# A change to a kernel

A Trainium2 kernel in raw Bass. Each change is traced through the code before it is run; then its result is given, and at the end why.

## The inputs

From the reference program:

~~~python
D_MODEL = 1024
BATCH = 1
SEQ = 256
DEPTH = 2
HEAD_DIM = 64
BLOCK = 128
SWA_Q_HEADS = 8
SWA_KV_HEADS = 2
SWA_GROUP = SWA_Q_HEADS // SWA_KV_HEADS
SWA_WINDOW = 128
SB_HEADS = 8
ROPE_THETA = 10000.0
SWA_WIDTH = SWA_Q_HEADS * HEAD_DIM
SWA_KV_WIDTH = SWA_KV_HEADS * HEAD_DIM
SB_WIDTH = SB_HEADS * HEAD_DIM
N_BRANCHES = 2
OFF_K_SWA = SWA_WIDTH
OFF_V_SWA = OFF_K_SWA + SWA_KV_WIDTH
OFF_Q_SB = OFF_V_SWA + SWA_KV_WIDTH
OFF_K_SB = OFF_Q_SB + SB_WIDTH
OFF_V_SB = OFF_K_SB + SB_WIDTH
OFF_GATE_SWA = OFF_V_SB + SB_WIDTH
OFF_GATE_SB = OFF_GATE_SWA + D_MODEL
IN_COLS = OFF_GATE_SB + D_MODEL
IN_SPLITS = (OFF_K_SWA, OFF_V_SWA, OFF_Q_SB, OFF_K_SB, OFF_V_SB, OFF_GATE_SWA, OFF_GATE_SB)
PEER_HEADS = 8
PEER_NKEYS = 128
PEER_EXPERTS = PEER_NKEYS * PEER_NKEYS
PEER_TOPK = 16
PEER_QDIM = 256
PEER_HALF = PEER_QDIM // 2
PEER_CHUNK = 128
N_MOD = 6
NORM_EPS = 1e-6
NEG_INF = -1e30
kernel_name = "hybrid_swa_stickbreak_peer_adaln"
_drawn_inputs = setup_inputs
def setup_inputs(seed: int = 0) -> dict:
    key = jax.random.key(seed)
    ks = jax.random.split(key, 20)
    f32 = jnp.float32
    d = D_MODEL
    x = jax.random.normal(ks[0], (BATCH, SEQ, d), f32)
    c = jax.random.normal(ks[1], (BATCH, d), f32)
    offsets = jax.random.randint(ks[2], (BATCH, 1), 0, 512, dtype=jnp.int32)
    positions = (offsets + jnp.arange(SEQ, dtype=jnp.int32)[None, :]).astype(jnp.int32)
    ada_w = jax.random.normal(ks[3], (DEPTH, d, N_MOD * d), f32) * d ** -0.5
    ada_b = jax.random.normal(ks[4], (DEPTH, N_MOD * d), f32) * 0.02
    norm1_g = 1.0 + 0.02 * jax.random.normal(ks[5], (DEPTH, d), f32)
    w_in = jax.random.normal(ks[6], (DEPTH, d, IN_COLS), f32) * d ** -0.5
    swa_sinks = jax.random.normal(ks[7], (DEPTH, SWA_Q_HEADS), f32) * 0.5
    w_branch_swa = jax.random.normal(ks[8], (DEPTH, SWA_WIDTH, d), f32) * SWA_WIDTH ** -0.5
    w_branch_sb = jax.random.normal(ks[9], (DEPTH, SB_WIDTH, d), f32) * SB_WIDTH ** -0.5
    w_out = jax.random.normal(ks[10], (DEPTH, d, d), f32) * d ** -0.5
    norm2_g = 1.0 + 0.02 * jax.random.normal(ks[11], (DEPTH, d), f32)
    peer_wq = jax.random.normal(ks[12], (DEPTH, d, PEER_HEADS * PEER_QDIM), f32) * d ** -0.5
    peer_subkeys = jax.random.normal(ks[13], (DEPTH, PEER_HEADS, 2, PEER_NKEYS, PEER_HALF), f32) * PEER_HALF ** -0.5
    peer_u = jax.random.normal(ks[14], (DEPTH, PEER_EXPERTS, d), f32) * d ** -0.5
    peer_v = jax.random.normal(ks[15], (DEPTH, PEER_EXPERTS, d), f32) * PEER_HEADS ** -0.5
    final_g = 1.0 + 0.02 * jax.random.normal(ks[16], (d,), f32)
    return {"x": x, "c": c, "positions": positions, "ada_w": ada_w, "ada_b": ada_b,
            "norm1_g": norm1_g, "w_in": w_in, "swa_sinks": swa_sinks,
            "w_branch_swa": w_branch_swa, "w_branch_sb": w_branch_sb, "w_out": w_out,
            "norm2_g": norm2_g, "peer_wq": peer_wq, "peer_subkeys": peer_subkeys,
            "peer_u": peer_u, "peer_v": peer_v, "final_g": final_g}
def setup_inputs(seed=0):
    import zlib
    import numpy as np
    out = dict(_drawn_inputs(seed))
    spreads = {}
    factors = {'swa_sinks': 5.8, 'final_g': 2.815}
    for name, (base, spread) in spreads.items():
        noise = np.random.default_rng([zlib.crc32(name.encode()), seed]).standard_normal(out[name].shape)
        drawn = base * np.exp(spread * noise) if base else spread * noise
        out[name] = __import__('jax').numpy.asarray(drawn.astype(out[name].dtype))
    for name, factor in factors.items():
        out[name] = (out[name] * factor).astype(out[name].dtype)
    return out
~~~

## The kernel

This version passes the check below. Parts that the changes do not touch are left out, as marked.

~~~python
from contextlib import ExitStack
import numpy as np
import concourse.bass as bass
# ... lines 4 to 9 stand in the diff
ALU = mybir.AluOpType
AX = mybir.AxisListType
P = 128
D = 1024
KD = D // P
T = 256
TT = T // P
HD = 64
CH = KD * P
RAW = 4
W = 4
AHEAD = 3
N_QK, N_V, N_PAD, N_G, N_BR, N_OUT, N_WQ, N_U, N_VV = 13, 5, 2, 16, 8, 8, 16, 128, 128
# ... lines 23 to 29 stand in the diff
M_G = M_PAD + N_PAD
M_BR = M_G + N_G
M_OUT = M_BR + N_BR
M_WQ = M_OUT + N_OUT
M_U = M_WQ + N_WQ
M_VV = M_U + N_U
assert SPLITS % RAW == 0 and M_G % W == 0 and M_U % W == 0
E_QKVG = 0
E_WQ = E_QKVG + N_QK + N_V + N_G
E_SK = E_WQ + N_WQ
E_U = E_SK + 8
EVACS = E_U + N_U // 2
assert EVACS % 2 == 0
# ... lines 43 to 48 stand in the diff
UNITS = 16
C_ID, C_TRI, C_ROT = 0, 128, 256
C_SWB = 384
C_SBM = C_SWB + 384
C_ONE = C_SBM + P
C_IOTA = C_SBM + T
C_MISC = C_IOTA + 128
NCONST = C_MISC + 4
B_QK = 0
B_VT = B_QK + 13 * T
B_GT = B_VT + TT * 640
B_Y = B_GT + 16 * T
B_MG = B_Y + KD * T
# ... lines 62 to 67 stand in the diff
B_SKV = B_QP + 16 * T
# ... lines 69 to 76 stand in the diff
K_IDX = K_RECS + 16 * 64
K_PREC = K_IDX + 768
K_PEQ = K_PREC + 64
# ... lines 80 to 86 stand in the diff
TWO_PI_2 = float(np.float32(2 * np.pi - TWO_PI_1) // 2 ** -19 * 2 ** -19)
TWO_PI_3 = float(2 * np.pi - TWO_PI_1 - TWO_PI_2)
PI_DOWN = 3.1415925
ROUND = 12582912.0
def constants():
# ... lines 92 to 104 left out
    half = HD // 2
# ... lines 106 to 110 left out
def build(nc, depth, consts, stream, ada, subkeys, params, xT, cT, pos, final_g, outT):
    with ExitStack() as ctx:
        def sb(name, shape, dt=F32):
            return ctx.enter_context(nc.sbuf_tensor(name, shape, dt))
        def sem(name):
            return ctx.enter_context(nc.semaphore(name))
        big = sb("big", [P, 2 * HB])
        raw = sb("raw", [P, RAW, CH])
        wsp = sb("wsp", [P, W, 2, CH], F32R)
        hs = sb("hs", [P, 2, KD * T], F32R)
        x = sb("x", [P, KD * T])
# ... lines 122 to 132 stand in the diff
        modn = sb("modn", [P, N_ADA1])
        gs = sb("gs", [P, 2 * KD])
        fg = sb("fg", [P, KD])
        st = sb("st", [P, 4, 16])
        acc = ctx.enter_context(nc.psum_tensor("acc", [P, 2, 512], F32))
        pg = ctx.enter_context(nc.psum_tensor("pg", [P, 2, 512], F32))
        yac = ctx.enter_context(nc.psum_tensor("yac", [P, 4, 512], F32))
# ... lines 140 to 148 stand in the diff
        chunk_done = sem("chunk_done")
        acc_free = sem("acc_free")
        pg_free = sem("pg_free")
        cact_ready = sem("cact_ready")
# ... lines 153 to 176 left out
        decode_done = sem("decode_done")
        gexp_in = sem("gexp_in")
# ... lines 179 to 187 stand in the diff
        alo_done = sem("alo_done")
        ytok_taken = sem("ytok_taken")
# ... lines 190 to 196 left out
        def col(base, n=1):
            return big[:, base:base + n]
        ident = con[:, C_ID:C_ID + P]
        tri = con[:, C_TRI:C_TRI + P]
        ones = con[:, C_ONE:C_ONE + P]
        rot = con[:, C_ROT:C_ROT + P]
        iota = con[:, C_IOTA:C_IOTA + P]
        iota16 = con[:, C_IOTA:C_IOTA + 16]
        invf = con[:, C_MISC:C_MISC + 1]
        eps = con[:, C_MISC + 1:C_MISC + 2]
# ... lines 207 to 214 stand in the diff
            return col(B_VT + t * 640, 640)
        def att(u, b):
            return col(B_AT + ((u % RU) * 4 + b) * 384, 384)
        def top(base, n):
            return col(B_TK + base, n)
        def half_of(h):
            return big[:, h * HB:(h + 1) * HB]
        class Steps:
            def __init__(self, eng, s):
                self.eng, self.s, self.n = eng, s, 0
            def mark(self, ins):
                self.n += 1
                ins.then_inc(self.s, 1)
            def join(self):
                self.eng.wait_ge(self.s, self.n)
            def link(self, ins):
                self.mark(ins)
                self.join()
            def clear(self):
                if self.n:
                    self.join()
                    self.eng.sem_clear(self.s)
                    self.n = 0
        def nth(L, per_layer, k, i=0, per=0):
            return L * per_layer + i * per + k
        def raw_landed(eng, L, n, i=0):
            eng.wait_ge(landed[n % RAW], nth(L, SPLITS // RAW * 16, (n // RAW + 1) * 16, i, 16))
        def act_high(act, L, m, i=0):
            raw_landed(act, L, m, i)
            act.wait_ge(chunk_done, nth(L, SPLITS, m + 1, i, 4))
            n = P if M_PAD <= m < M_G and isinstance(i, int) else CH
            nc.scalar.activation(wsp[:, m % W, 0, 0:n], raw[:, m % RAW, 0:n],
                                 ACT.Copy).then_inc(hi_done, 1)
        def dve_low(dve, L, m, i=0):
            dve.wait_ge(hi_done, nth(L, SPLITS, m + 1, i, 4))
            n = P if M_PAD <= m < M_G and isinstance(i, int) else CH
            nc.vector.tensor_tensor(wsp[:, m % W, 1, 0:n], raw[:, m % RAW, 0:n],
                                    wsp[:, m % W, 0, 0:n].bitcast(F32),
                                    ALU.subtract).then_inc(split_done, 1)
        def chunk_split(pe, L, m, i=0):
            pe.wait_ge(split_done, nth(L, SPLITS, m + 1, i, 4))
        def chunk_used(eng, L, m, i=0):
            eng.wait_ge(chunk_done, nth(L, SPLITS, W + m + 1, i, 4))
        TERMS = ((0, 1), (1, 0), (0, 0))
        def product(pe, out, m, k0=0, k1=KD):
            mm = None
            for k in range(k0, k1):
                for n, (a, b) in enumerate(TERMS):
                    mm = pe.matmul(out, wsp[:, m % W, a, k * P:(k + 1) * P], hs[:, b, k * T:(k + 1) * T],
# ... lines 264 to 267 left out
        def _(sp):
            sp.dma_start(con[:, :], consts).then_inc(inputs_in, 16)
            sp.dma_start(x[:, :], xT).then_inc(inputs_in, 16)
# ... lines 271 to 290 stand in the diff
                sp.wait_ge(xT_taken, nth(L, 4, 4))
                sp.dma_start(par[:, :], params[bass.ds(L, 1), :, :].rearrange("a p c -> p (a c)")).then_inc(
                    params_in, 16)
# ... lines 294 to 313 stand in the diff
        @block.tensor
        def _(pe):
            pe.sem_inc(chunk_done, W)
            pe.sem_inc(ada_used, 2)
            pe.sem_inc(g_done, 2)
            def ssq(n, count):
                pe.wait_ge(sq_done, count)
                for k in range(KD):
# ... lines 322 to 359 stand in the diff
                    pe.wait_ge(rope_done, nth(L, 5, 5))
                if u >= 2:
                    pe.wait_ge(d1_done, nth(L, UNITS, u - 1))
                if u < 8:
                    b, q, k = HD * (u // 4), qk(u % 4), qk(12)
                    pe.matmul(out[:, 0:P], q[b:b + HD, 0:P], k[b:b + HD, 0:P], start=True, stop=True)
                    mm = pe.matmul(out[:, P:384], q[b:b + HD, P:T], k[b:b + HD, 0:T], start=True, stop=True)
                else:
# ... lines 368 to 370 left out
                    mm = pe.matmul(out[:, T:384], k[b:b + HD, P:T], q[b:b + HD, P:T], start=True, stop=True)
                mm.then_inc(sc_done, 1)
# ... lines 373 to 378 stand in the diff
                    pe.wait_ge(d3_done, nth(L, 8, u - 9))
                if u < 8:
                    for j in range(3):
                        mm = pe.transpose(out[:, j * P:(j + 1) * P], att(u, 1)[:, j * P:(j + 1) * P], ident)
                else:
# ... lines 384 to 386 left out
                    mm = pe.matmul(out[:, T:384], tri, s[:, T:384], start=True, stop=True, skip_group_check=True)
                mm.then_inc(b_done, 1)
            def head_values(L, u):
# ... lines 390 to 400 left out
                pe.matmul(out[:, 0:T], vtok(0)[:, vc:vc + HD], w[:, 0:T], start=True, stop=False,
                          skip_group_check=True)
                pe.matmul(out[:, P:T], vtok(1)[:, vc:vc + HD], w[:, T:384], start=False, stop=True,
# ... lines 404 to 418 stand in the diff
                e = E_U + (half * HALF + c) // 2
                for a in range(2):
                    if gates:
                        gate_matrices(L, 0, c + a, i)
                    if a == 0:
                        pe.wait_ge(acc_free, nth(L, EVACS, e + 1, i, 2))
                    chunk_split(pe, L, m + a, i)
                    product(pe, acc[:, e % 2, a * T:(a + 1) * T], m + a).then_inc(chunk_done, 1)
            def value_chunk(L, half, c, i, start=False, stop=False):
                m = M_VV + half * HALF + c
                if c % 2 == 0:
                    pe.wait_ge(alo_done, nth(L, HALF, (half * HALF + c) // 2 + 1, i, 2))
                chunk_split(pe, L, m, i)
                for t in range(TT):
                    for n, (a, b) in enumerate(TERMS):
                        for w in range(2):
                            mm = pe.matmul(yac[:, 2 * t + w, :], hs[:, b, c * T + t * P:c * T + (t + 1) * P],
                                           wsp[:, m % W, a, w * 512:(w + 1) * 512],
                                           start=(start and n == 0), stop=(stop and n == 2),
                                           skip_group_check=True)
# ... lines 439 to 447 stand in the diff
                with pe.Fori(0, 3, 1) as i:
                    pe.wait_ge(src_done, nth(L, 4 * KD, KD))
                    for c in range(4):
# ... lines 451 to 463 stand in the diff
                    if s < UNITS:
                        head_scores(L, s)
                    if 2 <= s < UNITS + 2:
# ... lines 467 to 472 stand in the diff
                        chunk_split(pe, L, M_BR + c, i)
# ... lines 474 to 490 stand in the diff
                    pe.wait_ge(acc_free, nth(L, EVACS, E_SK + e + 1 if e > 1 else E_SK + 2))
                    for n in range(4):
                        mm = pe.matmul(acc[:, e % 2, n * P:(n + 1) * P],
                                       col(B_QP + (4 * q + n) * T + t * P, P),
                                       col(B_SUB + (4 * q + n) * P, P), start=True, stop=True)
# ... lines 496 to 503 stand in the diff
                    for n in range(3):
                        mm = pe.transpose(pg[:, t, n * P:(n + 1) * P], top(K_IDX + n * T + t * P, P), ident)
                mm.then_inc(selT_done, 1)
# ... lines 507 to 522 left out
                for g in range(4):
                    out = acc[:, g, :] if g < 2 else pg[:, g - 2, :]
                    for k in range(2):
                        for t in range(TT):
                            mm = pe.transpose(out[:, k * T + t * P:k * T + (t + 1) * P],
                                              col(t * D + (2 * g + k) * P, P), ident)
                    mm.then_inc(yT_done, 1)
            ssq(2, 2 * depth + 1)
        @block.scalar
        def _(act):
            a = Steps(act, act_step)
            act.sem_inc(acc_free, 2)
            nc_act = nc.scalar
            def rms(count):
                nc_act.activation(col(B_SQ, KD * T), x[:, :], ACT.Square).then_inc(sq_done, 1)
# ... lines 538 to 547 left out
            def store_mod(e, i=0):
                if e < N_ADA2:
                    nc_act.activation(mod[:, bass.ds(nth(i, 4, N_ADA1 + e), 1)], acc[:, e % 2, T:T + 1], ACT.Copy)
            def store(L, m, e, dst, i=0):
                chunk_used(act, L, m, i)
                store_mod(e, i)
                nc_act.activation(dst, acc[:, e % 2, 0:T], ACT.Copy).then_inc(acc_free, 1)
# ... lines 555 to 568 left out
            def head_a2(L, u):
                if u < 8:
                    act.wait_ge(b_done, nth(L, UNITS, u + 1))
                    nc_act.activation(att(u, 2), yac[:, u % 2, 0:384], ACT.Copy).then_inc(a2_done, 1)
                else:
                    act.wait_ge(d3_done, nth(L, 8, u - 8 + 1))
                    nc_act.activation(att(u, 1), att(u, 3), ACT.Exp).then_inc(a2_done, 1)
            def gelu_pair(L, half, c, i):
# ... lines 577 to 579 left out
                nc_act.activation(half_of(half)[:, bass.ds(nth(i, 4 * T, c * T), 2 * T)],
                                  acc[:, e % 2, :], ACT.Gelu).then_inc(acc_free, 1)
            def a_high(L, half, q, i):
# ... lines 583 to 585 left out
                nc_act.activation(hs[:, 0, q % 2 * 2 * T:(q % 2 + 1) * 2 * T],
                                  half_of(half)[:, bass.ds(nth(i, 4 * T, 2 * q * T), 2 * T)],
                                  ACT.Copy).then_inc(ahi_done, 1)
            act.wait_ge(inputs_in, 80)
            nc_act.activation(cact[:, KD:2 * KD], cact[:, 0:KD], ACT.Silu).then_inc(cact_ready, 1)
            act.wait_ge(angle_done, 1)
            nc_act.activation(sinT[:, :], qk(0), ACT.Sin)
            nc_act.activation(cosT[:, :], qk(1), ACT.Sin).then_inc(rope_table, 1)
            with act.Fori(0, depth, 1) as L:
# ... lines 595 to 601 left out
                with act.Fori(0, 3, 1) as i:
                    for c in range(4):
                        act_high(act, L, M_QK + c + AHEAD, i)
                        store(L, M_QK + c, E_QKVG + c, big[:, bass.ds(nth(i, 4 * T, B_QK + c * T), T)], i)
# ... lines 606 to 618 stand in the diff
                for s in range(UNITS + 5):
                    if s < N_G:
# ... lines 621 to 627 left out
                for k in range(KD):
# ... lines 629 to 631 left out
                    nc_act.activation(hs[:, 0, k * T:(k + 1) * T], col(B_Y + k * T, T),
                                      ACT.Copy).then_inc(src_hi, 1)
                act.wait_ge(acc_free, nth(L, EVACS, E_WQ + 2))
                nc_act.activation(col(B_GT, 16 * T), col(B_GT, 16 * T), ACT.Sigmoid).then_inc(sig_done, 1)
# ... lines 636 to 640 left out
                for k in range(KD):
                    act.wait_ge(pg_free, nth(L, N_BR + N_OUT, 2 + k + 1))
                    nc_act.activation(hs[:, 0, k * T:(k + 1) * T], col(B_MG + k * T, T),
                                      ACT.Copy).then_inc(src_hi, 1)
# ... lines 645 to 700 left out
        def _(dve):
# ... lines 702 to 743 left out
            def head_d2(L, u):
                dve.wait_ge(a1_done, nth(L, UNITS, u + 1))
                s = st[:, u % 4, :]
                if u < 8:
# ... lines 748 to 751 left out
                    v.tensor_scalar(p[:, P:384], p[:, P:384], s[:, 11:12], None,
                                    ALU.mult).then_inc(d2_done, 1)
                else:
                    d.link(v.scalar_tensor_tensor(att(u, 2), att(u, 0), 0.0, att(u, 1), ALU.max, ALU.add))
                    masked(att(u, 3), att(u, 2)).then_inc(d2_done, 1)
            def head_d3(L, u):
                dve.wait_ge(b_done, nth(L, UNITS, u + 1))
                v.tensor_tensor(att(u, 3), att(u, 0), yac[:, u % 2, 0:384], ALU.subtract).then_inc(d3_done, 1)
            def head_d4(L, u):
                dve.wait_ge(a2_done, nth(L, UNITS, u + 1))
                masked(att(u, 2), att(u, 1)).then_inc(d4_done, 1)
            def head_out(L, u):
# ... lines 764 to 766 left out
                v.tensor_copy(col(B_Y + c * T, T)[b:b + HD, :],
                              yac[b:b + HD, 2 + u % 2, 0:T]).then_inc(y_taken, 1)
# ... lines 769 to 779 left out
            def pair_topk(L, i):
                cand = top(K_CAND, 256)
                shape = [P, 16, 16]
# ... lines 783 to 786 left out
                top16(cand, top(K_CCUT, 256), top(K_BEST8, 16), pos_)
                d.mark(v.tensor_copy(big[:, bass.ds(nth(i, 16, B_TK + K_BEST), 16)], top(K_BEST8, 16)))
                d.mark(v.tensor_scalar(top(K_REC + 32, 16).bitcast(U32), pos_, 4, None, ALU.logical_shift_right))
# ... lines 790 to 807 stand in the diff
                    :, :, bass.ds(nth(i, 2 * GT, (g - back) * GT), GT)]
                v.tensor_tensor(dst, dst, pg[:, g, :].rearrange("p (t j) -> p j t", t=GT),
                                ALU.mult).then_inc(mul_done, 1)
            def chunks_and_gates(L, m, half, i, first=False, last=False, values=False):
                for g in range(2):
                    nh, ng, ni = (1, 0, 0) if last and g == 1 else (half, g + 1, i)
                    build_next = not (last and g == 1 and half == 1)
                    if values and not (last and g == 1):
# ... lines 816 to 829 stand in the diff
                v.tensor_tensor(hs[:, 1, s], half_of(half)[:, bass.ds(nth(i, 4 * T, 2 * q * T), 2 * T)],
                                hs[:, 0, s].bitcast(F32), ALU.subtract).then_inc(alo_done, 1)
# ... lines 832 to 841 left out
            d.link(v.tensor_scalar(turns, cang, np.pi, -2 * np.pi, ALU.is_gt, ALU.mult))
            d.link(v.tensor_tensor(cang, cang, turns, ALU.add))
            v.tensor_scalar(cang, cang, PI_DOWN, -PI_DOWN, ALU.min, ALU.max)
# ... lines 845 to 850 stand in the diff
            with dve.Fori(0, depth, 1) as L:
                dve.wait_ge(params_in, nth(L, 32, 32))
                d.link(v.tensor_tensor(mod[:, 0:N_ADA1], modn[:, :], par[:, 0:N_ADA1], ALU.add))
                v.scalar_tensor_tensor(gs[:, 0:KD], mod[:, 8:16], 1.0, par[:, 48:56],
                                       ALU.add, ALU.mult).then_inc(mod_ready, 1)
# ... lines 856 to 862 left out
                        dve_low(dve, L, c + AHEAD, i)
                for m in range(12, M_G):
# ... lines 865 to 870 stand in the diff
                    if 1 <= s < UNITS + 1:
                        head_d1(L, s - 1)
# ... lines 873 to 881 left out
                dve.wait_ge(acc_free, nth(L, EVACS, E_WQ + 2))
# ... lines 883 to 886 left out
                with dve.Fori(0, N_BR // 4, 1) as i:
                    dve.wait_ge(sig_done, nth(L, 1, 1))
                    for c in range(4):
# ... lines 890 to 895 left out
                        v.tensor_tensor(big[:, bass.ds(nth(i, 4 * T, B_MG + c * T), T)], ga, gb,
                                        ALU.add).then_inc(pg_free, 1)
                    d.clear()
                source_low(L, 2, B_MG)
                with dve.Fori(0, N_OUT // 4, 1) as i:
                    for c in range(4):
# ... lines 902 to 904 left out
                        v.scalar_tensor_tensor(xc, pg[:, c % 2, 0:T], mod[:, bass.ds(nth(i, 4, 16 + c), 1)],
                                               xc, ALU.mult, ALU.add).then_inc(pg_free, 1)
                normalised(1, nth(L, 2, 2))
                source_low(L, 3, B_H)
# ... lines 909 to 914 stand in the diff
                    for c in range(4):
                        dve_low(dve, L, M_U + c + AHEAD, i)
                        if c == 1:
                            subkey_topk(L, i)
# ... lines 919 to 926 stand in the diff
                                ALU.subtract).then_inc(gexp_in, 1)
                dve.wait_ge(gexp_done, nth(L, 1, 1))
                d.link(v.tensor_reduce(top(K_SUM, 16), e3, AX.X, ALU.add))
                d.link(v.reciprocal(top(K_SUM + 16, 16), top(K_SUM, 16)))
                dve.wait_ge(decode_done, nth(L, UNITS, UNITS))
                v.tensor_tensor(top(K_IDX + 512, 256).rearrange("p (u r) -> p u r", r=16), e3,
                                top(K_SUM + 16, 16).unsqueeze(2).to_broadcast([P, 16, 16]),
                                ALU.mult).then_inc(gates_ready, 1)
                dve.wait_ge(selT_done, nth(L, 1, 1))
# ... lines 936 to 951 stand in the diff
                with dve.Fori(1, ITERS - 1, 1) as i:
                    chunks_and_gates(L, M_U + HALF, 0, i)
                    d.clear()
# ... lines 955 to 974 left out
                for t in range(TT):
                    ins = v.tensor_copy(col(t * D, D), yac[:, 2 * t:2 * t + 2, :])
                ins.then_inc(ytok_taken, 1)
                for g in range(4):
                    out = acc[:, g, :] if g < 2 else pg[:, g - 2, :]
                    dve.wait_ge(yT_done, nth(L, 4, g + 1))
                    for k in (2 * g, 2 * g + 1):
                        xc = x[:, k * T:(k + 1) * T]
                        ins = v.scalar_tensor_tensor(xc, out[:, k % 2 * T:(k % 2 + 1) * T],
                                                     mod[:, 40 + k:41 + k], xc, ALU.mult, ALU.add)
                    ins.then_inc(xT_taken, 1)
                d.clear()
            normalised(2, 2 * depth + 1)
        @block.gpsimd
# ... lines 989 to 995 stand in the diff
                    s.link(g.tensor_copy(rec, big[:, bass.ds(nth(i, 64, B_TK + K_RECS), 64)]))
                    eq = top(K_PEQ, 256).rearrange("p (r a) -> p r a", a=16)
                    shape = [P, 16, 16]
                    for p in range(2):
# ... lines 1000 to 1004 left out
                        for n in (8, 4, 2):
                            s.link(g.tensor_tensor(eq[:, :, 0:n], eq[:, :, 0:n], eq[:, :, n:2 * n], ALU.add))
                        s.link(g.tensor_tensor(top(K_PRES + 16 * p, 16).unsqueeze(2), eq[:, :, 0:1], eq[:, :, 1:2],
                                               ALU.add))
# ... lines 1009 to 1026 stand in the diff
    return w.reshape(depth, KD, P, cols // P, P).transpose(0, 3, 2, 1, 4).reshape(depth, cols // P, P, CH)
def kernel(x, c, positions, ada_w, ada_b, norm1_g, w_in, swa_sinks, w_branch_swa, w_branch_sb,
           w_out, norm2_g, peer_wq, peer_subkeys, peer_u, peer_v, final_g):
# ... lines 1030 to 1051 left out
    ada = np.zeros((depth * N_ADA + N_ADA1, P, CH), f32)
    ada[:depth * N_ADA] = to_stream(ada_w).reshape(-1, P, CH)
    whole = np.zeros((depth * SPLITS + RAW, P, CH), f32)
    stream = whole[:depth * SPLITS].reshape(depth, SPLITS, P, CH)
# ... lines 1056 to 1081 left out
~~~

## The check

Each version is built for the chip and then run in the instruction-level simulator with its race detector on. The run must end, and the outputs must be finite and agree with the reference within bounds. A version can fail by a data race, a semaphore race, a deadlock, NaN or inf, wrong values, a read of memory that it has not written, or a refusal by the build. The simulator fills memory that was never written with NaN and refuses most reads of bytes that still belong to an earlier tile.

## Change 1, to the kernel above

~~~diff
--- before.py
+++ after.py
@@ -4,6 +4,7 @@
 from concourse import mybir
 F32 = mybir.dt.float32
 F32R = mybir.dt.float32r
+BF16 = mybir.dt.bfloat16
 I32 = mybir.dt.int32
 U32 = mybir.dt.uint32
 ACT = mybir.ActivationFunctionType
@@ -23,7 +24,7 @@
 SPLITS = N_QK + N_V + N_PAD + N_G + N_BR + N_OUT + N_WQ + N_U + N_VV
 N_ADA, N_ADA1 = 48, 16
 N_ADA2 = N_ADA - N_ADA1
-ADA_LOADS = (N_ADA2 // 2 + N_ADA1, N_ADA2 // 2)
+SA = 4
 M_QK = 0
 M_V = M_QK + N_QK
 M_PAD = M_V + N_V
@@ -43,6 +44,7 @@
 HALF = 64
 GT = 8
 GS = GT // 2
+GP = 3
 NG = T // GT
 ITERS = HALF // 4
 LAST_HEAD = [5, 6, 7, 8, 10, 12, 14, 16]
@@ -62,6 +64,7 @@
 B_AT = B_MG + KD * T
 RU = 8
 B_SQ = B_GT
+B_GT2 = B_GT + 8 * T
 B_H = B_Y
 HB = HALF * T
 B_QP = HB
@@ -69,8 +72,8 @@
 B_TK = B_SKV + 16 * 256
 B_SUB = 2 * HB - 16 * P
 B_RSTD = B_SUB - T
-B_ADA = B_RSTD - 2 * CH
-B_ADA0 = B_ADA - N_ADA1 * CH
+B_ADA = B_RSTD - SA * CH
+B_RES = B_ADA - 2 * 2 * P
 K_CUR, K_CUT, K_VAL, K_CAND, K_CCUT, K_REC, K_BEST8, K_POS = 0, 256, 512, 544, 800, 1056, 1120, 1136
 K_BEST = 1152
 K_RECS = K_BEST + 256
@@ -80,7 +83,7 @@
 K_PRES = K_PEQ + 256
 K_EXP = K_PRES + 32
 K_SUM = K_EXP + 256
-assert B_H + KD * T <= B_ADA0 and B_AT + RU * 4 * 384 <= B_ADA and B_TK + K_SUM + 32 <= B_ADA
+assert B_MG + 14 * CH <= B_RES and B_SQ + KD * T <= B_GT2 and B_AT + RU * 4 * 384 <= B_RES and B_TK + K_SUM + 32 <= B_RSTD
 NEG = -1e30
 LOWEST = -3.0e38
 TWO_PI_1 = 6.28125
@@ -122,11 +125,13 @@
         con = sb("con", [P, NCONST])
         cosT = sb("cosT", [P, T])
         sinT = sb("sinT", [P, T])
-        selT = sb("selT", [P, 2, T])
-        selg = sb("selg", [P, 2, T], F32R)
-        selc = sb("selc", [P, 2, GS])
-        ohi = sb("ohi", [P, 2, GS, P], F32R)
-        ohj = sb("ohj", [P, 2, 2, GT, HALF], F32R)
+        selT = sb("selT", [P, 2, T], BF16)
+        selg = sb("selg", [P, GP, T], BF16)
+        gres = sb("gres", [P, T])
+        iota8 = sb("iota8", [P, P, GT], BF16)
+        ohi = sb("ohi", [P, 2, P, GT], BF16)
+        eqj = sb("eqj", [P, HALF, GT], BF16)
+        ohj = sb("ohj", [P, 2, GP, HALF, GT], BF16)
         cact = sb("cact", [P, 2 * KD])
         par = sb("par", [P, 72])
         mod = sb("mod", [P, 48])
@@ -140,9 +145,13 @@
         inputs_in = sem("inputs_in")
         landed = [sem(f"landed{s}") for s in range(RAW)]
         params_in = sem("params_in")
-        first_ada_in = sem("first_ada_in")
+        first_ada_in = [sem(f"first_ada_in{n}") for n in range(4)]
+        first_ada_sums = sem("first_ada_sums")
         first_ada_done = sem("first_ada_done")
-        ada_in = [sem(f"ada_in{g}") for g in range(2)]
+        ada_in = [sem(f"ada_in{g}") for g in range(SA)]
+        ada_ready = sem("ada_ready")
+        vT_done = sem("vT_done")
+        vtok_ready = sem("vtok_ready")
         ada_used = sem("ada_used")
         hi_done = sem("hi_done")
         split_done = sem("split_done")
@@ -179,9 +188,7 @@
         gexp_done = sem("gexp_done")
         gates_ready = sem("gates_ready")
         selT_done = sem("selT_done")
-        sel_ready = sem("sel_ready")
-        ohi_done = sem("ohi_done")
-        ohj_done = sem("ohj_done")
+        oh_done = sem("oh_done")
         g_done = sem("g_done")
         mul_done = sem("mul_done")
         ahi_done = sem("ahi_done")
@@ -207,8 +214,10 @@
         one = con[:, C_MISC + 2:C_MISC + 3]
         rstd = col(B_RSTD, T)
         sinks = par[:, 64:72]
-        def adab(g):
-            return col(B_ADA + g * CH, CH)
+        def adab(g, n=CH):
+            return col(B_ADA + g * CH, n)
+        def ada_first(a):
+            return col(B_MG + a * CH if a < 14 else B_GT2 + (a - 14) * CH, CH)
         def qk(c):
             return col(B_QK + c * T, T)
         def vtok(t):
@@ -271,20 +280,18 @@
             sp.dma_start(cact[:, 0:KD], cT).then_inc(inputs_in, 16)
             sp.dma_start(cosT[:, :].bitcast(I32), pos).then_inc(inputs_in, 16)
             sp.dma_start(fg[:, :], final_g).then_inc(inputs_in, 16)
-            def load(n, L=0, i=0):
-                src = stream[bass.ds(nth(L, SPLITS, n, i, 4), 1), :, :]
+            def load(n, L, i, per):
+                src = stream[bass.ds(nth(L, SPLITS, n, i, per), 1), :, :]
                 sp.dma_start(raw[:, n % RAW, :], src.rearrange("a p c -> p (a c)")).then_inc(landed[n % RAW], 16)
             def load_ada(L, a, i=0, per=0):
-                g = a % 2
+                sp.wait_ge(ada_ready, nth(L, N_ADA, a + 1, i, per))
                 src = ada[bass.ds(nth(L, N_ADA, N_ADA1 + a, i, per), 1), :, :]
-                sp.dma_start(adab(g), src.rearrange("a p c -> p (a c)")).then_inc(ada_in[g], 16)
-            def steps(L, n, i=0):
-                for c in range(4):
-                    sp.wait_ge(split_done, nth(L, SPLITS, n + c - RAW + 1, i, 4))
-                    load(n + c, L, i)
-                    yield c
+                sp.dma_start(adab(a % SA), src.rearrange("a p c -> p (a c)")).then_inc(ada_in[a % SA], 16)
+            def load_next(L, n, i=0, per=4):
+                sp.wait_ge(split_done, nth(L, SPLITS, n - RAW + 1, i, per))
+                load(n, L, i, per)
             for a in range(N_ADA1):
-                sp.dma_start(col(B_ADA0 + a * CH, CH), ada[a, :, :]).then_inc(first_ada_in, 16)
+                sp.dma_start(ada_first(a), ada[a, :, :]).then_inc(first_ada_in[a // 4], 16)
             for n in range(RAW):
                 sp.dma_start(raw[:, n, :], stream[n, :, :]).then_inc(landed[n], 16)
             with sp.Fori(0, depth, 1) as L:
@@ -294,20 +301,17 @@
                 sp.dma_start(col(B_SUB, 2 * CH), subkeys[bass.ds(L, 1), :, :].rearrange("a p c -> p (a c)")).then_inc(
                     params_in, 16)
                 with sp.Fori(0, N_ADA2 // 4, 1) as i:
-                    for c in steps(L, RAW, i):
-                        sp.wait_ge(ada_used, nth(L, N_ADA, c + 1, i, 4))
+                    for c in range(4):
+                        load_next(L, RAW + c, i)
                         load_ada(L, c, i, 4)
-                with sp.Fori(0, (M_U - RAW - N_ADA2) // 4, 1) as i:
-                    for c in steps(L, RAW + N_ADA2, i):
-                        pass
-                with sp.Fori(0, ITERS, 1) as i:
-                    for c in steps(L, M_U, i):
-                        pass
-                    sp.wait_ge(ada_used, nth(L, N_ADA, 2 + N_ADA2, i, 1))
-                    load_ada(L, N_ADA2, i, 1)
-                with sp.Fori(0, (SPLITS + RAW - M_U - HALF) // 4, 1) as i:
-                    for c in steps(L, M_U + HALF, i):
-                        pass
+                with sp.Fori(0, N_ADA1 // 4, 1) as i:
+                    for c in range(8):
+                        load_next(L, RAW + N_ADA2 + c, i, 8)
+                        if c % 2 == 0:
+                            load_ada(L, N_ADA2 + c // 2, i, 4)
+                with sp.Fori(0, (SPLITS - 2 * N_ADA2) // 4, 1) as i:
+                    for c in range(4):
+                        load_next(L, RAW + 2 * N_ADA2 + c, i)
             sp.wait_ge(out_ready, KD)
             sp.dma_start(outT, col(B_H, KD * T)).then_inc(out_stored, 16)
             sp.wait_ge(out_stored, 16)
@@ -322,38 +326,36 @@
                     mm = pe.matmul(yac[:, 1, 0:T], ones, col(B_SQ + k * T, T),
                                    start=(k == 0), stop=(k == KD - 1))
                 mm.then_inc(ssq_done, 1)
-            def ada_product(out, w):
+            def ada_whole(out, w):
                 for k in range(KD):
                     mm = pe.matmul(out, w[:, k * P:(k + 1) * P], cact[:, KD + k:KD + k + 1],
                                    start=(k == 0), stop=(k == KD - 1), skip_group_check=True)
                 return mm
+            def ada_sums(out, w):
+                pe.matmul(out, w[:, 0:P], ones[:, 0:1], start=True, stop=False, skip_group_check=True)
+                return pe.matmul(out, w[:, P:2 * P], ones[:, 0:1], start=False, stop=True, skip_group_check=True)
+            def ada_product(L, a, out, i=0, per=0):
+                pe.wait_ge(ada_ready, nth(L, N_ADA, SA + a + 1, i, per))
+                ada_sums(out, col(B_RES + a % 2 * 2 * P, 2 * P)).then_inc(ada_used, 1)
             def ada_beside(L, e, i=0):
                 if e < N_ADA2:
-                    pe.wait_ge(ada_in[e % 2], nth(L, ADA_LOADS[e % 2] * 16, (e // 2 + 1) * 16, i, 32))
-                    ada_product(acc[:, e % 2, T:T + 1], adab(e % 2)).then_inc(ada_used, 1)
+                    ada_product(L, e, acc[:, e % 2, T:T + 1], i, 4)
             def by_features(L, m, e, i=0):
                 pe.wait_ge(acc_free, nth(L, EVACS, e + 1, i, 4))
                 ada_beside(L, e, i)
                 chunk_split(pe, L, m, i)
                 product(pe, acc[:, e % 2, 0:T], m).then_inc(chunk_done, 1)
-            def by_tokens(L, m, e):
-                pe.wait_ge(acc_free, nth(L, EVACS, e + 1))
-                ada_beside(L, e)
-                chunk_split(pe, L, m)
-                for t in range(TT):
-                    for k in range(KD):
-                        for n, (a, b) in enumerate(TERMS):
-                            mm = pe.matmul(acc[:, e % 2, t * P:(t + 1) * P],
-                                           hs[:, b, k * T + t * P:k * T + (t + 1) * P],
-                                           wsp[:, m % W, a, k * P:(k + 1) * P],
-                                           start=(k == 0 and n == 0), stop=(k == KD - 1 and n == 2))
-                mm.then_inc(chunk_done, 1)
             def rotate(L, n):
                 c = n if n < 4 else 12
                 e = E_QKVG + c
                 pe.wait_ge(acc_free, nth(L, EVACS, e + 3))
                 out = pg[:, n // 2, n % 2 * T:(n % 2 + 1) * T] if n < 4 else yac[:, 0, 0:T]
                 pe.matmul(out, rot, qk(c), start=True, stop=True).then_inc(rot_done, 1)
+            def v_transposed(L, c):
+                for t in range(TT):
+                    mm = pe.transpose(yac[:, 1 + c // 2, c % 2 * T + t * P:c % 2 * T + (t + 1) * P],
+                                      att(c, 1)[:, t * P:(t + 1) * P], ident)
+                mm.then_inc(vT_done, 1)
             def head_scores(L, u):
                 out = pg[:, u % 2, :]
                 if u < 2:
@@ -373,6 +375,8 @@
             def head_middle(L, u):
                 out = yac[:, u % 2, :]
                 pe.wait_ge(d2_done, nth(L, UNITS, u + 1))
+                if u == 0:
+                    pe.wait_ge(vtok_ready, nth(L, 3, 3))
                 if 2 <= u < 10:
                     pe.wait_ge(a2_done, nth(L, UNITS, u - 1))
                 elif u >= 10:
@@ -404,15 +408,14 @@
                           skip_group_check=True).then_inc(av_done, 1)
             def gate_matrices(L, half, s, i):
                 g, b = s // 2 % 2, s % 2
-                pe.wait_ge(ohi_done, nth(L, 4 * NG, 2 * half * NG + s + 1, i, 4))
                 if b == 0:
                     k = half * NG + s // 2
-                    pe.wait_ge(ohj_done, nth(L, 2 * NG, k + 1, i, 2))
+                    pe.wait_ge(oh_done, nth(L, 2 * NG, k + 1, i, 2))
                     pe.wait_ge(mul_done, nth(L, 2 * NG, k + 1, i, 2))
-                for t in range(GS):
-                    for a in (1, 0):
-                        mm = pe.matmul(pg[:, g, (b * GS + t) * HALF:(b * GS + t + 1) * HALF], ohi[:, b, t, :],
-                                       ohj[:, g, a, b * GS + t, :], start=(a == 1), stop=(a == 0))
+                for t in range(b * GS, (b + 1) * GS):
+                    for a in range(GP - 1, -1, -1):
+                        mm = pe.matmul(pg[:, g, t * HALF:(t + 1) * HALF], ohi[:, g, :, t],
+                                       ohj[:, g, a, :, t], start=(a == GP - 1), stop=(a == 0))
                 mm.then_inc(g_done, 1)
             def expert_pair(L, half, c, i, gates=False):
                 m = M_U + half * HALF + c
@@ -439,9 +442,13 @@
                 mm.then_inc(chunk_done, 1)
             pe.wait_ge(inputs_in, 80)
             pe.wait_ge(cact_ready, 1)
-            pe.wait_ge(first_ada_in, 16 * N_ADA1)
             for a in range(N_ADA1):
-                mm = ada_product(yac[:, 0, a:a + 1], col(B_ADA0 + a * CH, CH))
+                if a % 2 == 0:
+                    pe.wait_ge(first_ada_in[a // 4], 64)
+                    mm = ada_whole(yac[:, 0, a:a + 1], ada_first(a))
+                else:
+                    pe.wait_ge(first_ada_sums, a // 2 + 1)
+                    mm = ada_sums(yac[:, 0, a:a + 1], ada_first(a))
             mm.then_inc(first_ada_done, 1)
             with pe.Fori(0, depth, 1) as L:
                 ssq(0, nth(L, 2, 1))
@@ -451,13 +458,15 @@
                         by_features(L, M_QK + c, E_QKVG + c, i)
                 by_features(L, M_QK + 12, E_QKVG + 12)
                 for c in range(N_V):
-                    by_tokens(L, M_V + c, E_QKVG + N_QK + c)
+                    by_features(L, M_V + c, E_QKVG + N_QK + c)
                 for m in range(M_PAD, M_G):
                     chunk_split(pe, L, m)
                     pe.matmul(yac[:, 2, 0:2], wsp[:, m % W, 0, 0:P], wsp[:, m % W, 1, 0:2],
                               start=True, stop=True).then_inc(chunk_done, 1)
                 for n in range(5):
                     rotate(L, n)
+                for c in range(N_V):
+                    v_transposed(L, c)
                 for s in range(UNITS + 5):
                     if s < N_G:
                         by_features(L, M_G + s, E_QKVG + N_QK + N_V + s)
@@ -467,6 +476,9 @@
                         head_middle(L, s - 2)
                     if 4 <= s < UNITS + 4:
                         head_values(L, s - 4)
+                def ada_next(L, a, c, i):
+                    if c % 2:
+                        ada_product(L, N_ADA2 + a + c // 2, yac[:, 0, bass.ds(nth(i, 2, a + c // 2), 1)], i, 2)
                 with pe.Fori(0, N_BR // 4, 1) as i:
                     pe.wait_ge(src_done, nth(L, 4 * KD, 2 * KD))
                     for c in range(4):
@@ -474,17 +486,20 @@
                         pe.wait_ge(pg_free, nth(L, N_BR + N_OUT, c + 1, i, 4))
                         product(pe, pg[:, c % 2, 0:T], M_BR + c, 0, 4)
                         product(pe, pg[:, c % 2, T:2 * T], M_BR + c, 4, 8).then_inc(chunk_done, 1)
+                        ada_next(L, 0, c, i)
                 with pe.Fori(0, N_OUT // 4, 1) as i:
                     pe.wait_ge(src_done, nth(L, 4 * KD, 3 * KD))
                     for c in range(4):
                         chunk_split(pe, L, M_OUT + c, i)
                         pe.wait_ge(pg_free, nth(L, N_BR + N_OUT, N_BR + c + 1, i, 4))
                         product(pe, pg[:, c % 2, 0:T], M_OUT + c).then_inc(chunk_done, 1)
+                        ada_next(L, 4, c, i)
                 ssq(1, nth(L, 2, 2))
                 with pe.Fori(0, N_WQ // 4, 1) as i:
                     pe.wait_ge(src_done, nth(L, 4 * KD, 4 * KD))
                     for c in range(4):
                         by_features(L, M_WQ + c, E_WQ + c, i)
+                        ada_next(L, 8, c, i)
                 pe.wait_ge(params_in, nth(L, 32, 32))
                 for e in range(8):
                     t, q = e // 4, e % 4
@@ -496,8 +511,6 @@
                     mm.then_inc(sk_done, 1)
                 with pe.Fori(0, ITERS, 1) as i:
                     expert_pair(L, 0, 0, i)
-                    pe.wait_ge(ada_in[0], nth(L, ADA_LOADS[0] * 16, (N_ADA2 // 2 + 1) * 16, i, 16))
-                    ada_product(yac[:, 0, bass.ds(i, 1)], adab(0)).then_inc(ada_used, 1)
                     expert_pair(L, 0, 2, i)
                 pe.wait_ge(gates_ready, nth(L, 1, 1))
                 for t in range(TT):
@@ -606,13 +619,8 @@
                 act_high(act, L, M_QK + 12 + AHEAD)
                 store(L, M_QK + 12, E_QKVG + 12, qk(12))
                 for c in range(N_V):
-                    e = E_QKVG + N_QK + c
                     act_high(act, L, M_V + c + AHEAD)
-                    chunk_used(act, L, M_V + c)
-                    store_mod(e)
-                    dst = col(B_VT, TT * 640).rearrange("p (t f) -> p t f", t=TT)[:, :, c * P:(c + 1) * P]
-                    nc_act.activation(dst, acc[:, e % 2, 0:T].rearrange("p (t f) -> p t f", t=TT),
-                                      ACT.Copy).then_inc(acc_free, 1)
+                    store(L, M_V + c, E_QKVG + N_QK + c, att(c, 1)[:, 0:T])
                 for m in range(M_PAD, M_G):
                     act_high(act, L, m + AHEAD)
                 act.preload_act_table_set("natural_log_exp_and_others")
@@ -790,18 +798,19 @@
                 d.link(v.tensor_scalar(top(K_REC + 48, 16).bitcast(U32), pos_, 15, None, ALU.bitwise_and))
                 v.tensor_copy(big[:, bass.ds(nth(i, 64, B_TK + K_RECS), 64)],
                               top(K_REC, 64).bitcast(U32)).then_inc(topk_done, 1)
-            shape = [P, GT, HALF]
-            def mask(L, half, g, i):
+            def tokens_of(part, g, i, shape):
+                return part[:, bass.ds(nth(i, 2 * GT, g * GT), GT)].unsqueeze(1).to_broadcast(shape)
+            def masks(L, half, g, i):
                 if half or g:
                     dve.wait_ge(g_done, nth(L, 4 * NG, 2 * (half * NG + g), i, 4))
-                j = selT[:, 1, bass.ds(nth(i, 2 * GT, g * GT), GT)].unsqueeze(2).to_broadcast(shape)
-                d.mark(v.tensor_tensor(ohj[:, g % 2, 0], iota[:, half * HALF:(half + 1) * HALF].unsqueeze(1)
-                                       .to_broadcast(shape), j, ALU.is_equal))
-            def mask_times(g, a, i):
+                v.tensor_tensor(ohi[:, g % 2], iota8[:, :, :], tokens_of(selT[:, 0], g, i, [P, P, GT]), ALU.is_equal)
+                d.mark(v.tensor_tensor(eqj[:, :, :], iota8[:, half * HALF:(half + 1) * HALF, :],
+                                       tokens_of(selT[:, 1], g, i, [P, HALF, GT]), ALU.is_equal))
+            def gate_parts(g, i):
                 d.join()
-                part = selg[:, a, bass.ds(nth(i, 2 * GT, g * GT), GT)].bitcast(F32).unsqueeze(2)
-                return v.tensor_tensor(ohj[:, g % 2, a], ohj[:, g % 2, 0].bitcast(F32), part.to_broadcast(shape),
-                                       ALU.mult)
+                parts = selg[:, :, bass.ds(nth(i, 2 * GT, g * GT), GT)].unsqueeze(2).to_broadcast([P, GP, HALF, GT])
+                v.tensor_tensor(ohj[:, g % 2], eqj[:, :, :].unsqueeze(1).to_broadcast([P, GP, HALF, GT]), parts,
+                                ALU.mult).then_inc(oh_done, 1)
             def gate(L, half, g, i, back=0):
                 dve.wait_ge(g_done, nth(L, 4 * NG, 2 + 2 * (half * NG + g - back + 1), i, 4))
                 dst = half_of(half).rearrange("p (j t) -> p j t", t=T)[
@@ -816,14 +825,12 @@
                         a_low(L, 0, g + 1, i)
                     dve_low(dve, L, m + 2 * g + AHEAD, i)
                     if build_next:
-                        mask(L, nh, ng, ni)
+                        masks(L, nh, ng, ni)
                     if not (first and g == 0):
                         gate(L, half, 1 - g, i, back=2 if g == 0 else 0)
-                    if build_next:
-                        d.mark(mask_times(ng, 1, ni))
                     dve_low(dve, L, m + 2 * g + 1 + AHEAD, i)
                     if build_next:
-                        mask_times(ng, 0, ni).then_inc(ohj_done, 1)
+                        gate_parts(ng, ni)
             def a_low(L, half, q, i):
                 dve.wait_ge(ahi_done, nth(L, HALF, half * HALF // 2 + q + 1, i, 2))
                 s = slice(q % 2 * 2 * T, (q % 2 + 1) * 2 * T)
@@ -845,6 +852,15 @@
             v.tensor_scalar(ang, ang, PI_DOWN, -PI_DOWN, ALU.min, ALU.max).then_inc(angle_done, 1)
             dve.wait_ge(rope_table, 1)
             d.clear()
+            v.tensor_copy(iota8[:, :, :], iota.unsqueeze(2).to_broadcast([P, P, GT]))
+            dve.wait_ge(cact_ready, 1)
+            for a in range(1, N_ADA1, 2):
+                dve.wait_ge(first_ada_in[a // 4], 64)
+                w = ada_first(a)
+                w3 = w.rearrange("p (k f) -> p k f", k=KD)
+                d.link(v.tensor_tensor(w3, w3, cact[:, KD:2 * KD].unsqueeze(2).to_broadcast([P, KD, P]), ALU.mult))
+                d.link(v.tensor_tensor(w[:, 0:CH // 2], w[:, 0:CH // 2], w[:, CH // 2:CH], ALU.add))
+                v.tensor_tensor(w[:, 0:2 * P], w[:, 0:2 * P], w[:, 2 * P:4 * P], ALU.add).then_inc(first_ada_sums, 1)
             dve.wait_ge(first_ada_done, 1)
             d.link(v.tensor_copy(modn[:, :], yac[:, 0, 0:N_ADA1]))
             d.clear()
@@ -865,6 +881,14 @@
                     dve_low(dve, L, m + AHEAD)
                 for n in range(5):
                     rope(L, n)
+                for c in (0, 2, 4):
+                    n = min(2, N_V - c)
+                    dve.wait_ge(vT_done, nth(L, N_V, c + n))
+                    dst = col(B_VT, TT * 640).rearrange("p (t f) -> p t f", t=TT)
+                    for a in range(n):
+                        ins = v.tensor_copy(dst[:, :, (c + a) * P:(c + a + 1) * P],
+                                            yac[:, 1 + c // 2, a * T:(a + 1) * T].rearrange("p (t f) -> p t f", t=TT))
+                    ins.then_inc(vtok_ready, 1)
                 for s in range(UNITS + 5):
                     if s < N_G:
                         dve_low(dve, L, M_G + s + AHEAD)
@@ -909,6 +933,8 @@
                 with dve.Fori(0, N_WQ // 4, 1) as i:
                     for c in range(4):
                         dve_low(dve, L, M_WQ + c + AHEAD, i)
+                dve.wait_ge(ada_used, nth(L, N_ADA, 2 + N_ADA))
+                d.link(v.tensor_copy(modn[:, :], yac[:, 0, 0:N_ADA1]))
                 d.clear()
                 with dve.Fori(0, ITERS, 1) as i:
                     dve.wait_ge(acc_free, nth(L, EVACS, E_U + 2))
@@ -919,8 +945,6 @@
                         if c == 3:
                             pair_topk(L, i)
                     d.clear()
-                dve.wait_ge(ada_used, nth(L, N_ADA, 2 + N_ADA))
-                v.tensor_copy(modn[:, :], yac[:, 0, 0:N_ADA1])
                 best = top(K_BEST, 256).rearrange("p (u r) -> p u r", r=16)
                 e3 = top(K_EXP, 256).rearrange("p (u r) -> p u r", r=16)
                 v.tensor_tensor(e3, best, best[:, :, 0:1].to_broadcast([P, 16, 16]),
@@ -936,16 +960,16 @@
                 for t in range(TT):
                     tok = slice(t * P, (t + 1) * P)
                     v.tensor_copy(selT[:, :, tok], pg[:, t, 0:T].rearrange("p (n t) -> p n t", n=2))
-                    d.mark(v.tensor_copy(selg[:, 0, tok], pg[:, t, T:384]))
+                    d.mark(v.tensor_copy(gres[:, tok], pg[:, t, T:384]))
+                for a in range(GP):
+                    d.join()
+                    d.mark(v.tensor_copy(selg[:, a, :], gres[:, :]))
+                    if a < GP - 1:
+                        d.join()
+                        d.mark(v.tensor_tensor(gres[:, :], gres[:, :], selg[:, a, :], ALU.subtract))
                 d.join()
-                for t in range(TT):
-                    tok = slice(t * P, (t + 1) * P)
-                    ins = v.tensor_tensor(selg[:, 1, tok], pg[:, t, T:384], selg[:, 0, tok].bitcast(F32), ALU.subtract)
-                ins.then_inc(sel_ready, 1)
-                dve.wait_ge(sel_ready, nth(L, 1, 1))
-                mask(L, 0, 0, 0)
-                d.mark(mask_times(0, 1, 0))
-                mask_times(0, 0, 0).then_inc(ohj_done, 1)
+                masks(L, 0, 0, 0)
+                gate_parts(0, 0)
                 d.clear()
                 chunks_and_gates(L, M_U + HALF, 0, 0, first=True)
                 d.clear()
@@ -989,7 +1013,21 @@
         def _(pool):
             g = nc.gpsimd
             s = Steps(pool, pool_step)
+            pool.sem_inc(ada_ready, SA)
             with pool.Fori(0, depth, 1) as L:
+                with pool.Fori(0, N_ADA // SA, 1) as i:
+                    pool.wait_ge(cact_ready, 1)
+                    for a in range(SA):
+                        pool.wait_ge(ada_in[a], nth(L, N_ADA // SA * 16, 16, i, 16))
+                        pool.wait_ge(ada_used, nth(L, N_ADA, a + 1, i, SA))
+                        w = adab(a)
+                        w3 = w.rearrange("p (k f) -> p k f", k=KD)
+                        s.link(g.tensor_tensor(w3, w3, cact[:, KD:2 * KD].unsqueeze(2).to_broadcast([P, KD, P]),
+                                               ALU.mult))
+                        s.link(g.tensor_tensor(w[:, 0:CH // 2], w[:, 0:CH // 2], w[:, CH // 2:CH], ALU.add))
+                        g.tensor_tensor(col(B_RES + a % 2 * 2 * P, 2 * P), w[:, 0:2 * P], w[:, 2 * P:4 * P],
+                                        ALU.add).then_inc(ada_ready, 1)
+                    s.clear()
                 with pool.Fori(0, UNITS, 1) as i:
                     pool.wait_ge(topk_done, nth(L, UNITS, 1, i, 1))
                     rec = top(K_PREC, 64)
@@ -1009,18 +1047,6 @@
                     dst = top(K_IDX, 512).rearrange("p (n c) -> p n c", n=2)[:, :, bass.ds(i * 16, 16)]
                     g.tensor_copy(dst, top(K_PRES, 32).rearrange("p (n c) -> p n c", n=2)).then_inc(decode_done, 1)
                     s.clear()
-                for half in range(2):
-                    with pool.Fori(0, NG // 2, 1) as i:
-                        pool.wait_ge(sel_ready, nth(L, 1, 1))
-                        for q in range(4):
-                            pool.wait_ge(g_done, nth(L, 4 * NG, 2 * half * NG + q + 1, i, 4))
-                            s.link(g.tensor_copy(selc[:, q % 2, :],
-                                                 selT[:, 0, bass.ds(nth(i, 4 * GS, q * GS), GS)]))
-                            for t in range(GS):
-                                ins = g.tensor_scalar(ohi[:, q % 2, t, :], iota, selc[:, q % 2, t:t + 1], None,
-                                                      ALU.is_equal)
-                            ins.then_inc(ohi_done, 1)
-                        s.clear()
 def to_stream(w):
     depth, rows, cols = w.shape
     assert rows == D
~~~

### Trace

1. Hunks in order, no judgement.
 - Imports and constants: BF16; SA=4 replaces ADA_LOADS; GP=3; B_GT2, B_ADA, B_RES and the column assert.
 - Tensors: selT, selg, ohi, ohj become bf16; gres, iota8, eqj are new; selc goes.
 - Semaphores: four first_ada_in, first_ada_sums, four ada_in, ada_ready, vT_done, vtok_ready, oh_done; ohi_done, ohj_done, sel_ready go.
 - SP: load, load_ada, load_next, three loops.
 - PE: ada_whole, ada_sums, ada_product; by_tokens replaced by by_features plus v_transposed; gate_matrices; ada_next.
 - ACT: V chunks stored to att(c,1).
 - DVE: masks, gate_parts, iota8, first-ada products, vtok copies, earlier modn copy, three-part selg.
 - Pool: ada partial sums; the ohi loop is removed.

2. Columns of big. B_GT=4608, B_GT2=6656, B_Y=8704, B_MG=10752, B_AT=12800, B_TK=24576, B_RSTD=30464, B_ADA=26368, B_RES=25856. Fourteen first slots end at 25088, and the other two fill 6656 to 8704. att ends at 25088. B_TK+K_SUM+32=28416. The assert holds. The top-k area overlaps B_ADA and B_RES. DVE waits `ada_used` for 2+N_ADA before the top-k loop, so all 48 sums are consumed first. The next layer's loads sit behind SP's `xT_taken` wait. Closed.

3. SBUF bytes per partition. big 131072, raw 16384, wsp 32768, hs 16384, x 8192, con 4624, cosT and sinT 2048: 211472. The old selection tensors come to 2048+2048+32+4096+8192=16416. The new ones come to 1024+1536+1024+2048+4096+1024+6144=16896. The small ones are 64+288+192+64+64+32+256=960. Before: 228848. After: 229328, against 224 KiB = 229376. The old total already exceeded 208 KiB, so the 16 KiB DMA scratch is not taken from this kernel. Rounding con to 32 bytes adds 16 and it still fits. The margin is thin, but the sum closes.

4. SP loops. First: 8 trips, n=4..35 with ada 0..31. Second: 4 trips of 8, n=36..67 with ada 32..47. Third: 65 trips of 4, n=68..327, which is SPLITS+3. Ada load A waits `ada_ready` for A+1 with 4 pre-added, so item A-4 has left its slot. Each ada_in slot gets 12*16 per layer, as Pool counts. Closed.

5. Pool and PE ada. Pool item A waits `ada_used` for A+1 with 2 pre-added, so items up to A-2 are done and B_RES slot A%2 is free. PE waits `ada_ready` for SA+A+1, which is item A finished. Could it deadlock? Ada 32+k is loaded with n=36+2k, needing chunk 32+2k split; PE consumes it after chunk 37+2k. The last, A=47, needs chunk 62 split and is consumed after 67. No cycle. The arithmetic 1024 to 512 to 256, then two matmuls against ones, is the full sum. The columns of yac bank 0 run 0..15, and ssq uses bank 1. Each start clears only bits, and earlier finished columns keep their data, as the Trainium skill's PSUM page states.

6. First ada. PE waits 64 on each group of four DMAs, so only full totals are used. DVE handles odd a and PE waits `first_ada_sums` for a//2+1. Closed.

7. V path, ACT side. `store(L, M_V + c, E_QKVG + N_QK + c, att(c, 1)[:, 0:T])` writes att(c,1) from acc and increments acc_free, for e=13..17. PE then reads `att(c, 1)[:, t * P:(t + 1) * P]` in v_transposed, a function whose only semaphore action is `.then_inc(vT_done, 1)`. Which earlier wait on PE covers the stores?
 - by_features waits `acc_free` for e+1. With 2 pre-added, e=17 needs 18, so 16 evacuations: e=0..15. That covers c=0,1,2.
 - Pads m=18,19 wait split_done 19 and 20, hence hi_done 20 at most, which is act_high(19).
 - ACT's order in the V loop is c=3: act_high(19), then store e=16; c=4: act_high(20), then store e=17. So act_high(19) precedes store 16 and proves nothing about it.
 - rotate waits `acc_free` for e+3 with e=c. The last, c=12, waits 15, so 13 evacuations, fewer than already seen.
 
 Nothing orders v_transposed(3) and v_transposed(4) behind stores 16 and 17.

8. Could another edge carry it, such as DVE's split of a later chunk? PE's next chunk_split is for M_G=20, inside the s loop after the transposes. hi_done 21 would come from act_high(20), which follows store 16 but still not store 17, and it is too late anyway. DVE's vtok copies wait on vT_done, downstream of the read. In layer 0 the counts are 18 seen and 20 needed; in layer 1 both shift by EVACS. The gap exists in every layer. The bytes are SBUF att(3,1) and att(4,1): ACT writes, PE reads, unordered.

9. Rest of the V path. Transposes go to yac banks 1 to 3, DVE copies them, `vtok_ready` reaches 3 per layer, and head_middle u=0 waits 3L+3 before bank 1 is reused. Closed.

10. Gate path. masks for group G waits g_done 2G with 2 pre-added, so groups up to G-2 are done and slot G%2 is free. ohi precedes eqj on DVE, and gate_parts joins the eqj mark before oh_done. PE's wait k+1 at b=0 covers both halves. Indices up to 127 are exact in bf16; three bf16 parts carry the fp32 gate. gate_parts has three free dims per operand, which fits a 3-D pattern. Closed.

11. Weighing. The certain fault is the missing order between ACT's last two V stores and PE's transposes. Timing may often leave the values right, since pads, rotations and three earlier transposes come between, but no semaphore says so and the race detector is on. The thin SBUF margin is a lesser risk. The forecast is a data race on att(4,1), with att(3,1) likewise exposed.

Verdict before the run: it fails with a data race (chance of passing: 7 in 100).

### Result

The version was refused by the build.

~~~text
AssertionError: ran out of SBUF while allocating tensor st (dt.float32[128, 4, 16]); need 256B, have 64B (base=229280, top=229344)
  line 1105, in kernel: build(nc, depth, *aps, out)
  line 141, in build: st = sb("st", [P, 4, 16])
  line 117, in sb: return ctx.enter_context(nc.sbuf_tensor(name, shape, dt))
~~~

## Trying a fix

At `st` the allocator needs 256 bytes per partition and has 64, from base 229280 to top 229344, so it is 192 short. Step 3 counted to 229376 and took 229072 bytes before `st`. Rounding `con` makes that 229088; the base is 192 higher, and the top 32 lower. The change replaced 16416 bytes of selection tensors by 16896; `gres`, 1024 of them, set off the overrun. A repair must free 192 bytes. `gres` is short-lived scratch, and the equally wide `top(K_EXP, 256)` is idle: DVE waits `gexp_done`, last reads `e3` before `gates_ready`, and the tensor engine passes that before `selT_done`. Separately, step 7's missing order remains: evacuation e needs `acc_free` at e+3, so `v_transposed` must wait for it.

~~~diff
--- before.py
+++ after.py
@@ -128,5 +128,4 @@
         selT = sb("selT", [P, 2, T], BF16)
         selg = sb("selg", [P, GP, T], BF16)
-        gres = sb("gres", [P, T])
         iota8 = sb("iota8", [P, P, GT], BF16)
         ohi = sb("ohi", [P, 2, P, GT], BF16)
@@ -353,4 +352,5 @@
                 pe.matmul(out, rot, qk(c), start=True, stop=True).then_inc(rot_done, 1)
             def v_transposed(L, c):
+                pe.wait_ge(acc_free, nth(L, EVACS, E_QKVG + N_QK + c + 3))
                 for t in range(TT):
                     mm = pe.transpose(yac[:, 1 + c // 2, c % 2 * T + t * P:c % 2 * T + (t + 1) * P],
@@ -958,4 +958,5 @@
                                 ALU.mult).then_inc(gates_ready, 1)
                 dve.wait_ge(selT_done, nth(L, 1, 1))
+                gres = top(K_EXP, T)
                 for t in range(TT):
                     tok = slice(t * P, (t + 1) * P)
~~~

Without `gres` the base falls to 228256, and `st` ends at 228512, below 229344. The borrowed columns start at 28128; the activation engine overwrites them only in later chunks of half 1, which need splits that DVE issues after its last use of `gres`. The added wait covers V stores 16 and 17, neither of which needs a transpose, so no cycle arises. The main remaining risk is a fault in the large change that the refused build had hidden. Chance of passing: 77 in 100.

The patched version failed with a data race.

~~~text
RaceCondition: Single-core race (core 0)
WRITE(eqj) without proper synchronization with prior op READ(eqj) which is DVE instruction #777, but this WRITE is only synchronized with DVE instructions through #776.
Prior Instruction I-5248 : DVE TensorTensor wait:S[dve_step]>=10 out=[dt.bfloat16@ohj_set:[[3072, 128], [1, 1536]]] in=[dt.bfloat16@eqj_set:[[512, 128], [0, 3], [1, 512]], dt.bfloat16@selg_set:[[768, 128], [256, 3], [0, 64], [1, 8]]] op=AluOpType.mult  update:S[oh_done]++1
Current Instruction I-5261 : DVE TensorTensor out=[dt.bfloat16@eqj_set:[[512, 128], [1, 512]]] in=[dt.bfloat16@iota8_set:[[1024, 128], [1, 512]], dt.bfloat16@selT_set+264:[[512, 128], [0, 64], [1, 8]]] op=AluOpType.is_equal  update:S[dve_step]++1
~~~

### A second try, on top of the first

The refusal for space is gone, and the run now reaches a second fault that it hid; step 10 had called the gate path closed. `eqj` has one copy. I-5248 is `gate_parts`, reading `eqj` in DVE instruction #777 and adding to `oh_done`, not to `dve_step`. I-5261 is the next `masks`, at `selT` offset 264 (second row, tokens 8 on), and overwrites `eqj`. DVE is synchronized only through #776, the marked write of `eqj`: `d.clear` and `d.join` wait for marks, and the `g_done` wait for group 1 counts only older groups. A shared queue does not close this read-then-write. A repair must let `masks` wait until the preceding `gate_parts` is done. `oh_done` already counts these, one per group, so group half*NG+g needs that many, plus 2*NG per layer and two per trip.

~~~diff
--- before.py
+++ after.py
@@ -802,4 +802,5 @@
                 return part[:, bass.ds(nth(i, 2 * GT, g * GT), GT)].unsqueeze(1).to_broadcast(shape)
             def masks(L, half, g, i):
+                dve.wait_ge(oh_done, nth(L, 2 * NG, half * NG + g, i, 2))
                 if half or g:
                     dve.wait_ge(g_done, nth(L, 4 * NG, 2 * (half * NG + g), i, 4))
~~~

The calls build group 0, then 2i+1 and 2i+2 of each half, with group NG at the turn, so the count equals the `gate_parts` issued before each call. All those precede the wait in DVE's own order, so no cycle arises, and the very first wait asks for 0. Both writes in `masks` now follow the last read of `eqj`. A later fault, in the second layer or in the values, is the remaining risk. Chance of passing: 84 in 100.

The patched version passed the check.

The run shows that the patched version fits and that the detector finds no race in it. That a shared queue does not close the read-then-write on `eqj` is shown for the detector only; nothing was run on a chip. The patch cures the fault for the check and keeps the change. Its `oh_done` wait also holds back the `ohi` write, which does not touch `eqj`. The wait in `v_transposed` was never tested alone. Among the points of the tries that rest on left-out lines are what `gelu_pair` waits for before it writes the borrowed columns (lines 577 to 579), and the calls that end half 0 and build half 1 (lines 955 to 974). The columns lent to `gres` also lie in the next layer's second `adab` slot, behind SP's `xT_taken` wait.

## Why change 1 failed

Two rules decide, the first for the refusal and the second for the race that it hid. Each SBUF tensor must fit between the allocator's base at that point and its top, and the message gives both for `st`; the old selection tensors were 480 B smaller and fitted. And the race detector lets a compute instruction overwrite a scratch tile that another compute instruction read last only after a wait or an explicit drain that covers that reader, directly or through other semaphores, and on DVE's own queue too, as the first patched run shows. Before the change, each mask lived in a two-slot `ohj`, whose reuse `g_done` guarded; the single `eqj` lost that.

On a chip. The build refuses this version, so no program exists and nothing reaches a chip.

The trace in hindsight. Step 3 went wrong. Its sums are correct, but it set 229328 + 16 = 229344 against a nominal 229376 and wrote "The margin is thin, but the sum closes". It assumed that the allocator's base equals the summed sizes and that all 224 KiB can be used; the base stood 192 B above the sum, for a reason that the message does not give, and the top 32 B below 224 KiB. With 32 B left after growth of 480 B, any small reservation decides the case, so the step supported an open risk of refusal and not a closure. Step 11 then ranked a race first, although a build refusal precedes any run.

The race of steps 7 and 8 follows from the printed counts, but no run showed it: the wait in `v_transposed` stood in both patched runs.

Step 10 missed a hazard, and the first patched run showed it. It checked the two slots of `ohi` and `ohj`, and that `gate_parts` joins the `eqj` mark, which orders write before read. It did not ask what orders that read before the next `masks` rewrites the single `eqj`.

To carry over. When a change adds SBUF tensors to a nearly full raw kernel, compare the net growth in bytes with the free room, and leave a total that closes by only a few bytes as an open risk, since the base may stand above the summed sizes and the top below 229376. Here these two took 224 B, so the old total, 512 B below 224 KiB with `con` rounded, left 288 B of room for a growth of 480 B. For each new single-copy scratch tile, find the wait that puts its last read before the next write.
